# A change to a kernel

A Trainium2 kernel in raw Bass. Each change is traced through the code before it is run; then its result is given, and at the end why.

## The inputs

From the reference program:

~~~python
D_MODEL = 2048
BATCH = 1
SEQ = 256
DEPTH = 2
N_A = (DEPTH + 1) // 2
N_B = DEPTH - N_A
D_RNN = D_MODEL
LRU_BLOCK = 256
N_BLK = D_RNN // LRU_BLOCK
CONV_W = 4
LRU_C = 8.0
N_HEADS = D_MODEL // 128
NOPE_D = 128
ROPE_D = 64
QK_D = NOPE_D + ROPE_D
V_D = 128
Q_LORA = 512
KV_LORA = 512
ROPE_THETA = 10000.0
Q_BLOCK = 128
D_FF = ((8 * D_MODEL // 3 + 255) // 256) * 256
NORM_EPS = 1e-6
kernel_name = "yoco_rglru_mla_hybrid"
_drawn_inputs = setup_inputs
def setup_inputs(seed: int = 0) -> dict:
    key = jax.random.key(seed)
    ks = jax.random.split(key, 32)
    f32 = jnp.float32
    def w(k, shape, fan_in):
        return jax.random.normal(k, shape, f32) * (fan_in ** -0.5)
    def gain(k, shape):
        return 1.0 + 0.02 * jax.random.normal(k, shape, f32)
    def bias(k, shape):
        return 0.02 * jax.random.normal(k, shape, f32)
    x = jax.random.normal(ks[0], (BATCH, SEQ, D_MODEL), f32)
    offset = jax.random.randint(ks[1], (BATCH, 1), 0, 1024, dtype=jnp.int32)
    positions = offset + jnp.arange(SEQ, dtype=jnp.int32)[None, :]
    u = jax.random.uniform(ks[2], (N_A, D_RNN), f32, minval=0.9, maxval=0.999)
    a0 = u ** (1.0 / LRU_C)
    lru_lambda = jnp.log(a0) - jnp.log1p(-a0)
    return {
        "x": x,
        "positions": positions,
        "norm_mix": gain(ks[3], (DEPTH, D_MODEL)),
        "norm_ffn": gain(ks[4], (DEPTH, D_MODEL)),
        "lru_w_in": w(ks[5], (N_A, D_MODEL, 2 * D_RNN), D_MODEL),
        "lru_b_in": bias(ks[6], (N_A, 2 * D_RNN)),
        "lru_conv_w": w(ks[7], (N_A, CONV_W, D_RNN), CONV_W),
        "lru_conv_b": bias(ks[8], (N_A, D_RNN)),
        "lru_w_gate": w(ks[9], (N_A, N_BLK, LRU_BLOCK, 2 * LRU_BLOCK), LRU_BLOCK),
        "lru_b_gate": bias(ks[10], (N_A, N_BLK, 2 * LRU_BLOCK)),
        "lru_lambda": lru_lambda,
        "lru_w_out": w(ks[11], (N_A, D_RNN, D_MODEL), D_RNN),
        "lru_b_out": bias(ks[12], (N_A, D_MODEL)),
        "kv_norm_in": gain(ks[13], (D_MODEL,)),
        "w_dkv": w(ks[14], (D_MODEL, KV_LORA + ROPE_D), D_MODEL),
        "kv_latent_norm": gain(ks[15], (KV_LORA,)),
        "w_ukv": w(ks[16], (KV_LORA, N_HEADS, NOPE_D + V_D), KV_LORA),
        "k_norm": gain(ks[17], (QK_D,)),
        "w_dq": w(ks[18], (N_B, D_MODEL, Q_LORA), D_MODEL),
        "q_latent_norm": gain(ks[19], (N_B, Q_LORA)),
        "w_uq": w(ks[20], (N_B, Q_LORA, N_HEADS, QK_D), Q_LORA),
        "q_norm": gain(ks[21], (N_B, QK_D)),
        "w_o": w(ks[22], (N_B, N_HEADS * V_D, D_MODEL), N_HEADS * V_D),
        "ffn_w_in": w(ks[23], (DEPTH, D_MODEL, 2 * D_FF), D_MODEL),
        "ffn_w_out": w(ks[24], (DEPTH, D_FF, D_MODEL), D_FF),
    }
def setup_inputs(seed=0):
    import zlib
    import numpy as np
    out = dict(_drawn_inputs(seed))
    spreads = {}
    factors = {'norm_mix': 4.633,
     'norm_ffn': 2.833,
     'lru_b_gate': 8.0,
     'kv_norm_in': 8.0,
     'kv_latent_norm': 8.0,
     'k_norm': 8.0,
     'q_latent_norm': 8.0,
     'q_norm': 8.0,
     'lru_b_out': 2.974}
    for name, (base, spread) in spreads.items():
        noise = np.random.default_rng([zlib.crc32(name.encode()), seed]).standard_normal(out[name].shape)
        drawn = base * np.exp(spread * noise) if base else spread * noise
        out[name] = __import__('jax').numpy.asarray(drawn.astype(out[name].dtype))
    for name, factor in factors.items():
        out[name] = (out[name] * factor).astype(out[name].dtype)
    return out
~~~

## The kernel

This version passes the check below. Parts that the changes do not touch are left out, as marked.

~~~python
from contextlib import ExitStack
import numpy as np
import concourse.bass as bass
from concourse import mybir
F32 = mybir.dt.float32
F32R = mybir.dt.float32r
I32 = mybir.dt.int32
ALU = mybir.AluOpType
ACT = mybir.ActivationFunctionType
AX = mybir.AxisListType
P = 128
SEQ = 256
NT = SEQ // P
D = 2048
KT = D // P
FF = 5632
W = 512
KC = 4
FB = FF // W
# ... lines 20 to 32 left out
C_LOUT = C_GEL + 16
C_UP0 = C_LOUT + 16
# ... lines 35 to 38 left out
C_WO = C_PAIR + 2 * PAIRS
C_UP1 = C_WO + 16
C_DOWN1 = C_UP1 + 8 * FB
CHUNKS = C_DOWN1 + 4 * FB
DOWN_C = (C_LOUT, C_DOWN0, C_WO, C_DOWN1)
DOWN_G = (4, 2 * FB, 4, 2 * FB)
DOWN_G0 = (0, 4, 4 + 2 * FB, 8 + 2 * FB)
HI0 = {"x": 0, "lru": 16, 0: 80, 1: 96, "mix": 112, 2: 128}
LO0 = {"x": 0, 0: 16, 1: 32, "mix": 48, 2: 64}
G_MIX0, G_FFN0, G_KV, G_MIX1, G_FFN1, G_CKV, G_CQ, G_KN, G_QN = 0, 16, 32, 48, 64, 80, 84, 88, 89
ROWS_A = 90
B_IN, CONV_W, CONV_B = 0, 32, 96
# ... lines 51 to 67 stand in the diff
    return 4 * g if g < 2 else 8 + 4 * (g % 2)
TWO_PI = (6.28125, float(np.floor((2 * np.pi - 6.28125) * 2 ** 20) / 2 ** 20))
TWO_PI += (float(2 * np.pi - sum(TWO_PI)),)
PI_DOWN = 3.1415925
def build_program(nc, a, out):
    x, positions = a["x"], a["positions"]
    ctx = ExitStack()
    with ctx:
        def sb(name, shape, dt=F32, stack=ctx):
            return stack.enter_context(nc.sbuf_tensor(name, shape, dt))
        def sem(name):
            return ctx.enter_context(nc.semaphore(name))
        h = sb("h", [P, NT, D])
        act = sb("act", [P, KT, 2, SEQ], F32R)
        act_hi, act_lo = (act[:, :, part, :] for part in range(2))
        with nc.sbuf_tensor("raw", [P, 4, KC, W], F32) as raw_t:
            pass
        raw_lo_t = sb("raw_lo", [P, 4, KC, W], F32R)
        w_hi_t = sb("w_hi", [P, 4, KC, W], F32R)
        with nc.sbuf_tensor("t_raw", [P, LO_TILES, W], F32) as t_raw:
            pass
        w_lo_t = sb("w_lo", [P, LO_TILES, W], F32R)
# ... lines 90 to 97 stand in the diff
        utmp = sb("utmp", [P, 4, 260])
        ident = sb("ident", [P, P])
        mask = sb("mask", [P, 3 * P])
# ... lines 101 to 113 left out
        with nc.sbuf_tensor("feat", [P, 4 * FB, SEQ], F32) as feat:
# ... lines 115 to 133 left out
        with ExitStack() as over:
            sb("feat_0_19", [P, 20, SEQ], F32, over)
            bout = sb("bout", [P, D], F32, over)
            rows = sb("rows", [P, 3, P], F32, over)
            sp = sb("sp", [P, 6, KT], F32, over)
            diag = sb("diag", [P, NT, P], F32, over)
# ... lines 140 to 147 stand in the diff
        cq = flat[:, 5 * SEQ:5 * SEQ + NT * Q_LORA].rearrange("p (t d) -> p t d", t=NT)
        gate_in = [gtmp[:, t, :].rearrange("p (a b) -> p a b", a=2) for t in range(NT)]
        gate_in += [utmp[:, 2 * t:2 * t + 2, 0:SEQ] for t in range(NT)]
# ... lines 151 to 155 left out
        SS_X, SS_D, SS_T, RS = 0, 2, 10, 12
# ... lines 157 to 161 left out
        w0_in = [sem(f"w0_in{kk}") for kk in range(KC - 1)]
# ... lines 163 to 170 left out
        w_hi_done = sem("w_hi_done")
        w_lo_done = sem("w_lo_done")
        chunk_used = sem("chunk_used")
# ... lines 174 to 194 left out
        rstd_done = sem("rstd_done")
        ms_done = sem("ms_done")
# ... lines 197 to 231 left out
        side_copied = sem("side_copied")
# ... lines 233 to 237 left out
        g_sum = sem("g_sum")
        g_sum_hi = sem("g_sum_hi")
# ... lines 240 to 245 stand in the diff
        p1_done = sem("p1_done")
        u_step = sem("u_step")
        u_done = sem("u_done")
        c_gate = sem("c_gate")
# ... lines 250 to 309 left out
        def _(sp_):
# ... lines 311 to 390 left out
        def col(row_tile, c):
            return cols[:, row_tile, c:c + 1]
        def stat(c, n=1):
            return stats[:, c:c + n]
        gain = {"x": G_MIX0, 0: G_FFN0, 1: G_KV, "mix": G_MIX1, 2: G_FFN1}
        def hT_bank(kind, b, q):
            return ps[((4, 5), (6, 7), (0, 2), (1, 3))[b][q // 2] if kind == 1 else 2 * b + q // 2]
        def hT_psum(kind, b, q):
            return hT_bank(kind, b, q)[:, (q % 2) * SEQ:(q % 2 + 1) * SEQ]
# ... lines 400 to 419 left out
        def gate_block_done(eng, n):
            if n % 2:
                eng.wait_ge(chunk_used, C_GATE + n // 2 + 1)
            else:
                eng.wait_ge(gate_half, n // 2 + 1)
        def source_ready(eng, d, g):
            if d == 0:
                eng.wait_ge(y_done, g + 1)
            elif d == 2:
                eng.wait_ge(o_done, 2 * g + 2)
            else:
                eng.wait_ge(gT_act, g % FB + (FB * (d // 2) + 1))
        def chunk_size(n):
            if C_DKV <= n < C_DQ:
                return 2 * DKV
# ... lines 435 to 451 stand in the diff
            banks = banks_of((half + d) % 2 == 1)[0]
            return banks if d % 2 else [banks[n] for n in (0, 2, 1, 3)]
# ... lines 454 to 458 left out
        def _(act):
            A = nc.scalar
            def split(m, s, of_pair=False):
# ... lines 462 to 465 left out
                if not (isinstance(m, int) and m == 0):
                    act.wait_ge(chunk_used, 4 * m + s - 3)
                A.activation(flat_chunk(w_hi, s, size), flat_chunk(raw, s, size), ACT.Copy).then_inc(w_hi_done, 1)
            def act_tiles(kind, b):
                if kind != "x":
                    act.wait_ge(hT_mm, kind * NB + b + 1)
                for q in range(4):
                    k = 4 * b + q
                    if kind == "x":
# ... lines 475 to 484 stand in the diff
                                     ACT.Copy).then_inc(hT_copied, 1)
            def squares(d, b):
# ... lines 487 to 493 left out
            def stationary(d, g, slot):
                source_ready(act, d, g)
                if d in (1, 3):
                    act.wait_ge(chunk_used, DOWN_C[d] + (2 * g - 2 if g >= 4 else 2 * g - 6))
                elif d == 2:
                    act.wait_ge(chunk_used, C_PAIR if g < 2 else DOWN_C[d] - (g == 2))
                else:
                    act.wait_ge(chunk_used, DOWN_C[d] - 3 + g)
                A.activation(act_hi[:, slot:slot + 4, :], feat[:, 4 * (g % FB):4 * (g % FB) + 4, :],
                             ACT.Copy).then_inc(st_hi, 1)
# ... lines 504 to 509 left out
            def split_sums(m, s, q, e, tiles=UP_TILES, g_no=None):
                b21, b12 = tiles[1], tiles[2]
                first = slice(0, b21 + 1, b21)
                act.wait_ge(chunk_used, 4 * m + s - 3)
                if g_no is not None:
                    act.wait_ge(g_sum, g_no + 1)
                    j = g_no % (2 * len(DOWN_SUMS)) % 3
                    A.activation(s_hi[:, j, :, :], s_raw[:, j, :, :], ACT.Copy).then_inc(g_sum_hi, 1)
                act.wait_ge(raw_in[s], 16 * m + 16)
                A.activation(w_hi[s][:, first, :], raw[s][:, first, :], ACT.Copy)
                A.activation(w_hi[s][:, 3, :], raw[s][:, 3, :], ACT.Copy)
                act.wait_ge(t_sum, 3 * q + 1)
                A.activation(sum_hi_tiles(e)[:, 0:2, :], sum_tiles(t_raw, e)[:, 0:2, :], ACT.Copy).then_inc(sum_hi, 1)
                act.wait_ge(t_sum, 3 * q + 2)
                A.activation(w_hi[s][:, b12, :], raw[s][:, b12, :], ACT.Copy).then_inc(sum_hi, 1)
                act.wait_ge(t_sum, 3 * q + 3)
                A.activation(sum_hi_tiles(e)[:, 2, :], sum_tiles(t_raw, e)[:, 2, :], ACT.Copy).then_inc(w_hi_done, 1)
# ... lines 527 to 535 left out
            def two_pass(f):
                d = 2 * f + 1
                c0 = DOWN_C[d]
                def p1_out(n, half):
                    act.wait_ge(chunk_used, c0 + n + 1)
                    act.wait_ge(h_shared, 2 * f + half)
                    A.activation(gtmp[:, 0, :], banks_of(half == 0)[1][0][:, :], ACT.Copy).then_inc(p1_done, 1)
# ... lines 543 to 579 left out
                        squares(d, 1)
                    split((DOWN_C[d] + n + 4) // 4, n % 4)
                into_next(d, DOWN_C[d] + KT)
# ... lines 583 to 598 stand in the diff
                        if u in (3, 4) and isinstance(i, int) and i == FB - 1:
                            stationary(d + 1, u - 3, act_slot(u - 3))
# ... lines 601 to 614 stand in the diff
                    if u == 3:
                        act.wait_ge(side_done, f + 1)
                        A.activation(s_hi, side, ACT.Copy).then_inc(side_hi, 1)
                    if u == 7:
                        act.wait_ge(chunk_used, c0 + 8)
                        act.wait_ge(rstd_done, d + 1)
# ... lines 621 to 632 stand in the diff
                act.wait_ge(w0_in[kk] if kk < KC - 1 else raw_in[0], 16)
                A.activation(w_hi[0][:, kk, :], raw[0][:, kk, :],
                             ACT.Copy).then_inc(w_hi_done if kk == KC - 1 else w0_hi, 1)
            def first_tile(k):
                act.wait_ge(xT_mm, k + 1)
                A.activation(act_hi[:, k, :], xT_psum(0, k), ACT.Copy,
                             scale=col(0, gain["x"] + k)).then_inc(act_hi_done, 1)
            def half_split(s, half):
                act.wait_ge(raw_in[s] if half else half_in[s], 16)
                two = slice(2 * half, 2 * half + 2)
                A.activation(w_hi[s][:, two, :], raw[s][:, two, :],
                             ACT.Copy).then_inc(w_hi_done if half else half_hi, 1)
# ... lines 645 to 660 left out
            def rec_hi_block(n):
# ... lines 662 to 666 left out
                A.activation(rec_split[:, n % 4, 0, :, :], feat[:, 2 * n:2 * n + 2, :], ACT.Copy).then_inc(rec_hi, 1)
            for n in range(C_REC, C_GATE):
                j = n // 4
                if n == 5:
                    act.wait_ge(lam_done, 1)
                    A.activation(sp[:, 1, :], sp[:, 0, :], ACT.Exp, scale=-1.0).then_inc(lam_exp, 1)
# ... lines 673 to 696 left out
            def decay_tiles(k0):
# ... lines 698 to 703 left out
                for k in range(k0, k0 + 4):
                    A.activation(feat[:, 32 + k % 8, :], feat[:, 16 + k, :], ACT.Exp,
                                 scale=decay[:, 0, k:k + 1]).then_inc(a_done, 1)
# ... lines 707 to 710 left out
                for k in range(k0, k0 + 4):
                    A.activation(feat[:, 16 + k, :], feat[:, 16 + k, :], ACT.Tanh,
                                 scale=decay[:, 1, k:k + 1]).then_inc(tanh_done, 1)
# ... lines 714 to 743 left out
            for j in range(8):
# ... lines 745 to 750 left out
                for k in (2 * j, 2 * j + 1):
                    A.activation(act_hi[:, k, :], feat[:, k, :], ACT.Copy,
                                 scale=col(0, G_MIX1 + k)).then_inc(act_hi_done, 1)
                if j == 7:
                    act.wait_ge(rstd_done, 2)
                    act.wait_ge(act_lo_done, LO0["mix"] + 16)
                    for t in range(NT):
                        for hf in range(2):
                            A.activation(ckr[:, t, hf * HALF:(hf + 1) * HALF], ps[4 + 2 * hf + t][:, 0:HALF], ACT.Copy,
                                         scale=stat(RS + 4 + t)).then_inc(ckr_done, 1)
# ... lines 761 to 769 left out
            def latent_hi(i, g0):
                act.wait_ge(cT_mm, i + 1)
                for q in range(LT):
                    A.activation(act_hi[:, 4 * i + q, :], latent_psum(i, q), ACT.Copy,
                                 scale=col(0, g0 + q)).then_inc(c_hi, 1)
# ... lines 775 to 786 left out
            def pair(m, u, live=True, mid=True, old=True, first=False, group=None):
# ... lines 788 to 813 left out
                if mid:
                    act.wait_ge(t_mm, p)
                    A.activation(knT[:, :, :].rearrange("p e s -> p (e s)"), ps[4][:, :], ACT.Copy, scale=col(0, G_KN))
                    A.activation(qnT[:, :, :].rearrange("p e s -> p (e s)"), ps[5][:, :], ACT.Copy,
                                 scale=col(0, G_QN)).then_inc(t_act, 1)
# ... lines 819 to 829 left out
                if old:
                    act.wait_ge(o_mm, p - 1)
                    A.activation(feat[:, bass.ds(2 * p - 4, 2), :], ps[7][:, :].rearrange("p (e s) -> p e s", e=2),
                                 ACT.Copy).then_inc(o_done, 1)
# ... lines 834 to 852 left out
        def _(dve):
            V = nc.vector
            def split(m, s, of_pair=False, to=w_lo):
# ... lines 856 to 858 left out
                dve.wait_ge(w_hi_done, 4 * m + s + 1)
                V.tensor_tensor(flat_chunk(to, s, size), flat_chunk(raw, s, size),
                                flat_chunk(w_hi, s, size).bitcast(F32), ALU.subtract).then_inc(w_lo_done, 1)
            def lo_tile(k, src, g):
                return V.scalar_tensor_tensor(out=act_lo[:, k, :], in0=src, scalar=g,
                                              in1=act_hi[:, k, :].bitcast(F32), op0=ALU.mult, op1=ALU.subtract)
            def act_tiles(kind, b):
                for q in range(4):
                    k = 4 * b + q
                    if kind == "x":
                        dve.wait_ge(act_hi_done, k + 1)
                    elif q % 2 == 0:
# ... lines 871 to 878 stand in the diff
                dve.wait_ge(st_hi, n)
# ... lines 880 to 891 stand in the diff
                V.tensor_tensor(t4, b12, b21, ALU.add).then_inc(t_sum, 1)
            def split_sums(m, s, q, e):
                dve.wait_ge(sum_hi, 2 * q + 1)
                V.tensor_tensor(sum_tiles(w_lo_t, e)[:, 0:2, :], sum_tiles(t_raw, e)[:, 0:2, :],
                                sum_hi_tiles(e)[:, 0:2, :].bitcast(F32), ALU.subtract)
                dve.wait_ge(sum_hi, 2 * q + 2)
                dve.wait_ge(t_sum, 3 * q + 3)
                V.tensor_tensor(flat_chunk(raw_lo, s, KC * W), flat_chunk(raw, s, KC * W),
                                flat_chunk(w_hi, s, KC * W).bitcast(F32), ALU.subtract)
                dve.wait_ge(w_hi_done, 4 * m + s + 1)
                V.tensor_tensor(sum_tiles(w_lo_t, e)[:, 2, :], sum_tiles(t_raw, e)[:, 2, :],
                                sum_hi_tiles(e)[:, 2, :].bitcast(F32), ALU.subtract).then_inc(w_lo_done, 1)
            def shared_add(shared, n_p1, n_done):
                n = 2 * n_p1
                dve.wait_ge(p1_done, n_p1 + 1)
                V.tensor_tensor(mix[:, 0, :], gtmp[:, 0, :], shared[2][:, :], ALU.add).then_inc(u_step, 1)
                dve.wait_ge(u_step, n + 1)
                V.tensor_tensor(gtmp[:, 1, :], mix[:, 0, :], shared[3][:, :], ALU.add).then_inc(u_step, 1)
                dve.wait_ge(u_step, n + 2)
                V.tensor_tensor(mix[:, 1, :], gtmp[:, 1, :], shared[1][:, :], ALU.add)
                V.tensor_tensor(mix[:, 0, :], mix[:, 0, :], shared[1][:, :], ALU.add).then_inc(u_done, 1)
                dve.wait_ge(u_done, n_done + 1)
            def down_sums(f, n):
                d, g_no = 2 * f + 1, down_sum_no(n)
                v, o, j = n % PASS_UNITS, 2 * len(DOWN_SUMS) * f + g_no, g_no % 3
                m, s = (DOWN_C[d] + n) // 4, n % 4
                dve.wait_ge(gT_act, FB * f + v // 2 + 1)
                dve.wait_ge(chunk_used, 4 * m + s - 3)
                a11, a21 = feat[:, 2 * v, 0:P], feat[:, 2 * v, P:SEQ]
                a12, a22 = feat[:, 2 * v + 1, 0:P], feat[:, 2 * v + 1, P:SEQ]
                V.tensor_tensor(s_raw[:, j, 0, :], a22, a21, ALU.subtract).then_inc(g_sum_step, 1)
                V.tensor_tensor(s_raw[:, j, 2, :], a11, a21, ALU.subtract)
                dve.wait_ge(g_sum_step, 2 * o + 1)
                V.scalar_tensor_tensor(out=s_raw[:, j, 1, :], in0=s_raw[:, j, 0, :], scalar=-1.0, in1=a11,
                                       op0=ALU.mult, op1=ALU.subtract).then_inc(g_sum_step, 1)
                dve.wait_ge(g_sum_step, 2 * o + 2)
                V.tensor_tensor(s_raw[:, j, 3, :], a12, s_raw[:, j, 1, :], ALU.add).then_inc(g_sum, 1)
                sums(m, s, down_unit_no(f, n), g_no % 2, DOWN_TILES)
# ... lines 930 to 942 left out
            def results_to_h(d, half, units):
                result = pass_banks(d, half)
# ... lines 945 to 983 left out
            def two_pass(f):
# ... lines 985 to 996 left out
                for n in range(DOWN_UNITS - 4):
# ... lines 998 to 1006 left out
                    if n + 4 < DOWN_UNITS and down_sum(n + 4):
                        down_sums(f, n + 4)
# ... lines 1009 to 1012 left out
                    into_next(d, DOWN_C[d] + DOWN_UNITS, PASS_UNITS)
            def up(f, c0, d):
# ... lines 1015 to 1029 stand in the diff
                    dve.wait_ge(chunk_used, 8 * i + (c0 + 8))
                    for t in range(NT):
                        V.tensor_tensor(gtmp[:, t, :], gtmp[:, t, :], result[2 * t][:, :], ALU.add).then_inc(c_gate, 1)
                    for t in range(NT):
                        k = V.tensor_tensor(mix[:, t, :], result[2 * t + 1][:, :], mix[:, t, :], ALU.subtract)
                    k.then_inc(r_done, 1)
                    dve.wait_ge(r_done, i + S_BLOCKS * f)
                    dve.wait_ge(silu_done, i + (FB * f + 1))
# ... lines 1038 to 1066 stand in the diff
                        V.tensor_tensor(side[:, :, 2, :], a11, a21, ALU.subtract).then_inc(u_done, 1)
                        dve.wait_ge(u_side, 2 * f + 1)
                        V.scalar_tensor_tensor(out=side[:, :, 1, :], in0=side[:, :, 0, :], scalar=-1.0, in1=a11,
                                               op0=ALU.mult, op1=ALU.subtract).then_inc(u_side, 1)
                        dve.wait_ge(u_side, 2 * f + 2)
                        V.tensor_tensor(side[:, :, 3, :], a12, side[:, :, 1, :], ALU.add).then_inc(side_done, 1)
                    if u == 4:
# ... lines 1074 to 1093 stand in the diff
                ins.then_inc(prep, 1)
                dve.wait_ge(prep, n_prep[0])
# ... lines 1096 to 1106 left out
            def columns(n, r, c0, c1, bank):
                dve.wait_ge(cols_mm, n)
                V.tensor_copy(cols[:, r, c0:c1], bank[:, c0:c1]).then_inc(cols_done, 1)
            def first_split(kk):
                if kk < KC - 1:
                    dve.wait_ge(w0_hi, kk + 1)
                else:
                    dve.wait_ge(w_hi_done, 1)
                V.tensor_tensor(w_lo[0][:, kk, :], raw[0][:, kk, :], w_hi[0][:, kk, :].bitcast(F32),
                                ALU.subtract).then_inc(w_lo_done if kk == KC - 1 else w0_lo, 1)
            def first_tile(k):
                dve.wait_ge(act_hi_done, k + 1)
                lo_tile(k, xT_psum(0, k), col(0, gain["x"] + k)).then_inc(act_lo_done, 1)
            def half_split(s, half):
                if half:
                    dve.wait_ge(w_hi_done, s + 1)
# ... lines 1123 to 1125 left out
                V.tensor_tensor(w_lo[s][:, two, :], raw[s][:, two, :], w_hi[s][:, two, :].bitcast(F32),
                                ALU.subtract).then_inc(w_lo_done if half else half_lo, 1)
# ... lines 1128 to 1421 left out
        def _(pool):
            G = nc.gpsimd
# ... lines 1424 to 1441 left out
            def rstd(ss, rs, n, width, signal):
                step(G.tensor_scalar(stat(rs, n), stat(ss, n), 1.0 / width, EPS, ALU.mult, ALU.add))
                G.tensor_tensor(stat(rs, n), stat(rs, n), minus_half[:, 0:n], ALU.pow).then_inc(signal, 1)
            pool.wait_ge(w_lo_done, 2)
# ... lines 1446 to 1450 left out
            pool.dma_start(bout[:, :], a["lru_b_out"][0:1, :].broadcast_to([P, D])).then_inc(bout_in, 16)
            pool.wait_ge(bout_in, 16)
            for t in range(NT):
                i = G.tensor_tensor(h[:, t, :], h[:, t, :], bout[:, :], ALU.add)
            i.then_inc(bout_added, 1)
            pool.wait_ge(sin_done, 1)
            for kind in range(2):
                for t in range(NT):
                    for half in range(2):
                        cut = slice(32 * half, 32 * half + 32)
                        other = slice(32 - 32 * half, 64 - 32 * half)
                        G.tensor_tensor(rope_c[:, kind, t, cut], ang[:, 7, t, :], rope_g[:, kind, cut], ALU.mult)
# ... lines 1463 to 1471 stand in the diff
            step(G.memset(qrT[0:ROPE, 1, :], 0.0))
            G.memset(stat(POOL_SLOT), 0.0).then_inc(qz_done, 1)
            pool.wait_ge(c_sq, 1)
            rstd(SS_C, RS_C, 2, KV_LORA, c_rstd)
            for t in range(NT):
                for e in range(2):
                    step(G.tensor_scalar(stat(SS_KR4 + 2 * t + e), stat(SS_KR + t), 1.0, QK * EPS, ALU.mult, ALU.add))
            pool.wait_ge(cq_sq, 2)
            rstd(SS_Q, RS_Q, 2, Q_LORA, c_rstd)
            with pool.Fori(0, PAIRS) as p:
                for n, (ss_ready, ss, more, rs, signal) in enumerate((
                        (k_ss, SS_K, SS_KR4, RS_K, k_rs), (q_ss, SS_QH, QK_EPS4, RS_QH, q_rs))):
                    pool.wait_ge(ss_ready, p + 1)
                    G.tensor_tensor(stat(rs, 4), stat(ss, 4), stat(more, 4), ALU.add).then_inc(pair_step, 1)
                    pool.wait_ge(pair_step, 4 * p + (2 * n + 1))
                    G.tensor_tensor(stat(rs, 4), stat(rs, 4), stat(INV_QK4, 4), ALU.mult).then_inc(pair_step, 1)
                    pool.wait_ge(pair_step, 4 * p + (2 * n + 2))
# ... lines 1489 to 1494 stand in the diff
            def products(outs, k, t_of, s, kk, c0, width, first, last):
                for t in range(NT):
                    hi, lo = (buf[:, k, t * P:(t + 1) * P] for buf in (act_hi, act_lo))
                    passes = ((hi, w_hi), (hi, w_lo), (lo, w_hi))
                    for n, (x_part, w_part) in enumerate(passes):
                        wp = t_of(w_part, s, kk)[:, c0:c0 + width]
                        i = T.matmul(outs[t], x_part, wp, start=first and n == 0, stop=last and n == 2)
                return i
            def chunk_rows(buf, s, kk):
                return buf[s][:, kk, :]
            def chunk(m, s, outs, k0, first, last, width=W, rows_of=chunk_rows, between=None, at=2, low_parts=0):
                pe.wait_ge(w_lo_done, 4 * m + s + 1)
# ... lines 1507 to 1512 left out
                i.then_inc(chunk_used, 1)
# ... lines 1514 to 1521 left out
            def transpose_g(n, banks):
                pe.wait_ge(g_done, n)
                for q in range(4):
                    for t in range(NT):
                        i = T.transpose(banks[q // 2][:, (q % 2) * SEQ + t * P:(q % 2) * SEQ + (t + 1) * P],
                                        gtmp[:, t, q * P:(q + 1) * P], ident[:, :])
                i.then_inc(gT_mm, 1)
# ... lines 1529 to 1534 left out
            def plain_unit(s, k0, result, first, last, ks=(0, 1), tiles=UP_TILES, lo=raw_lo, halves=(0, 1)):
                for kk in ks:
                    for t in range(NT):
                        for half in halves:
                            w = tuple(buf[s][:, tiles[2 * half + kk], :] for buf in (w_hi, lo))
                            i = product(result[2 * t + half], x_tile(k0 + kk, t), w, first and kk == 0,
                                        last and kk == 1)
                return i
# ... lines 1543 to 1551 left out
            def sum_unit(s, e, j, k0, result, shared, first, last, gT_needed, tiles=UP_TILES):
                own = [tuple(buf[s][:, n, :] for buf in (w_hi, raw_lo)) for n in tiles]
                t1, t3, t4 = ((sum_hi_tiles(e)[:, n, :], sum_tiles(w_lo_t, e)[:, n, :]) for n in range(3))
                s1, s2, s3, s4 = ((s_hi[:, j, r, :], s_lo[:, j, r, :]) for r in range(4))
                b11, b21, t2, b22 = own
                product(result[0], x_tile(k0 + 1, 0), b21, False, False)
                product(result[2], x_tile(k0 + 1, 1), t4, False, False)
                product(result[1], s4, b22, False, False)
                product(shared[2], s2, t2, first, last)
                product(shared[3], s3, t3, first, last)
                if first:
                    pe.wait_ge(gT_act, gT_needed)
# ... lines 1564 to 1583 stand in the diff
                        e.then_inc(chunk_used, 1)
                for u in range(8):
                    pe.wait_ge(act_lo_done, LO0[d] + max(8, 2 * u + 2))
                    pe.wait_ge(w_lo_done, c0 + u + 1)
# ... lines 1588 to 1596 stand in the diff
                for n in units:
                    if half == 0:
                        pe.wait_ge(w_lo_done, DOWN_C[d] + n + 1)
                    i = plain_unit(n, tile_of(d, 0, n), pass_banks(d, 0), n == 0, False, tiles=DOWN_TILES, lo=w_lo, halves=(half,))
                    if half:
                        i.then_inc(chunk_used, 1)
            def projection_unit(d, n, between=None):
                half, v = divmod(n, KT // 2)
                s, k0, result = n % 4, tile_of(d, half, v), pass_banks(d, half)
# ... lines 1606 to 1612 left out
                pe.wait_ge(w_lo_done, DOWN_C[d] + n + 1)
# ... lines 1614 to 1624 left out
                i.then_inc(chunk_used, 1)
# ... lines 1626 to 1628 left out
            def two_pass(f):
                d = 2 * f + 1
                for n in range(DOWN_UNITS):
                    half, v = divmod(n, PASS_UNITS)
                    result, shared = banks_of(half == 0)
                    s, k0 = n % 4, act_slot(n // 2) + 2 * (n % 2)
                    if v == 0:
                        pe.wait_ge(u_done, (FB + 2) * f + FB + half)
# ... lines 1637 to 1868 left out
def kernel(**inputs):
# ... lines 1870 to 1880 left out
    result = run_bass_kernel_spmd(nc, [feeds], core_ids=[0])
    return result.results[0]["out"]
~~~

## The check

Each version is built for the chip and then run in the instruction-level simulator with its race detector on. The run must end, and the outputs must be finite and agree with the reference within bounds. A version can fail by a data race, a semaphore race, a deadlock, NaN or inf, wrong values, a read of memory that it has not written, or a refusal by the build. The simulator fills memory that was never written with NaN and refuses most reads of bytes that still belong to an earlier tile.

## Change 1, to the kernel above

~~~diff
--- before.py
+++ after.py
@@ -51,17 +51,24 @@
 ROWS_B = 112
 B_GATE, LAM = 0, 32
 ROWS_C = 48
-LO_TILES = 18
 LO_AT = (0, 10, 6, 14)
 SIDE_AT = 12
-S_UNITS = (2, 4, 6)
+UP_SUMS = ((2, 4, 6), (2, 3, 5, 6))
+UP_PLACE = ({2: 1, 4: 0, 6: 1}, {2: 0, 3: 1, 5: 0, 6: 1})
+SIDE_UNITS = (2, 3, 4, 5, 6)
+SIDES = len(SIDE_UNITS)
+LO_TILES = SIDE_AT + 2 * SIDES
+FIRST_SUM, LAST_SUM = 2, 6
 S_BLOCKS = FB - 1
 PASS_UNITS = 2 * FB
 DOWN_UNITS = 2 * PASS_UNITS
 DOWN_SUMS = (2, 5, 7, 10, 12, 15, 17)
 UP_TILES, DOWN_TILES = (0, 1, 2, 3), (0, 2, 1, 3)
 SUM_BLOCKS = S_BLOCKS + 2
-SUMS = len(S_UNITS) * S_BLOCKS + 2 * len(DOWN_SUMS)
+POOL_UNITS = 2 * (FB - 2)
+TWO_BLOCKS = len(UP_SUMS[0]) + len(UP_SUMS[1])
+UP_TOTAL = TWO_BLOCKS * S_BLOCKS // 2
+SUMS = UP_TOTAL + 2 * len(DOWN_SUMS)
 def wo_slot(g):
     return (4 * g + 8) % KT
 def act_slot(g):
@@ -90,8 +97,8 @@
         raw, raw_lo, w_hi = ([t[:, s, :, :] for s in range(4)] for t in (raw_t, raw_lo_t, w_hi_t))
         w_lo = [w_lo_t[:, LO_AT[s]:LO_AT[s] + KC, :] for s in range(4)]
         def side_tiles(t, r):
-            return t[:, SIDE_AT + 3 * r:SIDE_AT + 3 * r + 3, :].rearrange("p a n -> p (a n)").rearrange(
-                "p (j r c) -> p j r c", j=3, r=4)
+            return t[:, SIDE_AT + SIDES * r:SIDE_AT + SIDES * (r + 1), :].rearrange("p a n -> p (a n)").rearrange(
+                "p (j r c) -> p j r c", j=SIDES, r=4)
         s_hi, s_lo = side_tiles(w_lo_t, 0), side_tiles(w_lo_t, 1)
         s_raw = side_tiles(t_raw, 1)
         gtmp = sb("gtmp", [P, NT, W])
@@ -140,8 +147,9 @@
             ones = sb("ones", [P, P], F32, over)
         feat = sb("feat_all", [P, 4 * FB, SEQ])
         flat = feat[:, :, :].rearrange("p a b -> p (a b)")
-        side_a = feat[:, 32:38, :].rearrange("p (j k) s -> p j k s", j=3)
-        side = feat[:, 38:44, :].rearrange("p a s -> p (a s)").rearrange("p (j r c) -> p j r c", j=3, r=4)
+        side_a = feat[:, 44 - 4 * SIDES:44 - 2 * SIDES, :].rearrange("p (j k) s -> p j k s", j=SIDES)
+        side = feat[:, 44 - 2 * SIDES:44, :].rearrange("p a s -> p (a s)").rearrange(
+            "p (j r c) -> p j r c", j=SIDES, r=4)
         mix = utmp[:, :, :].rearrange("p a b -> p (a b)")[:, 0:2 * W].rearrange("p (t w) -> p t w", t=NT)
         xn = flat[:, 0:NT * D].rearrange("p (t d) -> p t d", t=NT)
         ckr = flat[:, 0:NT * DKV].rearrange("p (t d) -> p t d", t=NT)
@@ -240,6 +248,7 @@
         g_sum_lo = sem("g_sum_lo")
         bank_done = sem("bank_done")
         h_shared = sem("h_shared")
+        pool_lo = sem("pool_lo")
         out_ready = sem("out_ready")
         t_sum = sem("t_sum")
         sum_hi = sem("sum_hi")
@@ -435,17 +444,24 @@
             return KC * 2 * QK if C_PAIR <= n < C_WO and n % 2 else KC * W
         def flat_chunk(buf, s, size):
             return buf[s].rearrange("p k n -> p (k n)")[:, 0:size]
-        def is_sum(i, u):
-            return u in S_UNITS and not (isinstance(i, int) and i in (0, FB))
-        def unit_no(f, i, u):
-            return 3 * i + (SUMS * f - 3 + S_UNITS.index(u))
+        def block_after(at):
+            return (0, 0) if at is None else (at[0], 1) if at[1] == 0 else (at[0] + 1, 0)
+        def is_sum(at, u):
+            return at is not None and u in UP_SUMS[at[1]]
+        def unit_no(f, at, u):
+            j, par = at
+            return TWO_BLOCKS * j + (SUMS * f + par * len(UP_SUMS[0]) + UP_SUMS[par].index(u))
+        def odd_tiles(buf, s):
+            return buf[s][:, 1:KC:2, :]
+        def pool_lo_needed(f, i, u):
+            return 2 * i + (POOL_UNITS * f + u - 3)
         def down_sum(n):
             return n % PASS_UNITS in DOWN_SUMS
         def down_sum_no(n):
             half, v = divmod(n, PASS_UNITS)
             return len(DOWN_SUMS) * half + DOWN_SUMS.index(v)
         def down_unit_no(f, n):
-            return SUMS * f + 3 * S_BLOCKS + down_sum_no(n)
+            return SUMS * f + UP_TOTAL + down_sum_no(n)
         def banks_of(odd):
             return (ps[4:8], ps[0:4]) if odd else (ps[0:4], ps[4:8])
         def pass_banks(d, half):
@@ -475,10 +491,10 @@
                         act.wait_ge(xT_mm, k + 1)
                     A.activation(act_hi[:, k, :], xT_psum(b, q) if kind == "x" else hT_psum(kind, b, q), ACT.Copy,
                                  scale=col(0, gain[kind] + k)).then_inc(act_hi_done, 1)
-                    if kind in (0, 2) and b and q == 1:
+                    if kind in (0, 2) and q % 2 and k // 2 in SIDE_UNITS:
                         for n in range(2):
-                            i = A.activation(side_a[:, b - 1, n, :], hT_psum(kind, b, n), ACT.Copy,
-                                             scale=col(0, gain[kind] + 4 * b + n))
+                            i = A.activation(side_a[:, SIDE_UNITS.index(k // 2), n, :], hT_psum(kind, b, q - 1 + n),
+                                             ACT.Copy, scale=col(0, gain[kind] + k - 1 + n))
                         i.then_inc(side_copied, 1)
                     if kind == 1 and q % 2:
                         A.activation(feat[:, k - 1:k + 1, :].rearrange("p a b -> p (a b)"), hT_bank(1, b, q)[:, :],
@@ -583,16 +599,19 @@
             def up(f, c0, d):
                 def silu(t, src):
                     return A.activation(gtmp[:, t, :], src, ACT.Silu, scale=stat(RS + 2 * (d + 1) + t))
-                def following(i, u):
-                    i, u = i + u // 4, (u + 4) % 8
+                def following(i, at, u):
+                    if u >= 4:
+                        i, at = i + 1, block_after(at)
+                    u = (u + 4) % 8
                     if isinstance(i, int) and i == FB:
                         down_split(f, u)
-                    elif is_sum(i, u):
-                        split_sums(2 * i + ((c0 + u) // 4), u % 4, unit_no(f, i, u), u % 4 // 2)
+                    elif is_sum(at, u):
+                        split_sums(2 * i + ((c0 + u) // 4), u % 4, unit_no(f, at, u), UP_PLACE[at[1]][u])
                     else:
                         split(2 * i + ((c0 + u) // 4), u % 4)
-                def body(i, odd):
-                    result, shared = banks_of(odd)
+                def body(j, par):
+                    i, at = 2 * j + (1 + par), (j, par)
+                    result, shared = banks_of(par == 0)
                     for u in range(8):
                         if u == 0:
                             gT_out(i - 1, i + FB * f, shared[0:2])
@@ -601,14 +620,14 @@
                         if u == 6:
                             act.wait_ge(chunk_used, 8 * i + (c0 + 7))
                             A.activation(gtmp[:, 0, :], shared[0][:, :], ACT.Copy).then_inc(p1_done, 1)
-                            following(i, 5)
+                            following(i, at, 5)
                         if u == 7:
                             for t in range(NT):
                                 act.wait_ge(c_gate, 2 * i + (2 * S_BLOCKS * f - 1 + t))
                                 k = silu(t, gtmp[:, t, :])
                             k.then_inc(silu_done, 1)
                         if u != 5:
-                            following(i, u)
+                            following(i, at, u)
                 for u in range(8):
                     if u == 1:
                         act_tiles(d, 3)
@@ -621,12 +640,12 @@
                         for t in range(NT):
                             k = silu(t, ps[2 * t][:, :])
                         k.then_inc(silu_done, 1)
-                    following(0, u)
+                    following(0, None, u)
                 with act.Fori(0, S_BLOCKS // 2 - 1) as j:
-                    body(2 * j + 1, True)
-                    body(2 * j + 2, False)
-                body(FB - 2, True)
-                body(FB - 1, False)
+                    body(j, 0)
+                    body(j, 1)
+                body(S_BLOCKS // 2 - 1, 0)
+                body(S_BLOCKS // 2 - 1, 1)
             dst, src = vec_loads[0]
             act.dma_start(dst, src, allow_slow_non_contiguous=True).then_inc(vec_in, 16)
             def first_split(kk):
@@ -871,8 +890,8 @@
                         dve.wait_ge(act_hi_done, HI0[kind] + k + 2)
                         if kind == 1:
                             dve.wait_ge(hT_copied, k // 2 + 1)
-                        elif b and q == 0:
-                            dve.wait_ge(side_copied, 3 * (kind // 2) + b)
+                        elif k // 2 in SIDE_UNITS:
+                            dve.wait_ge(side_copied, SIDES * (kind // 2) + SIDE_UNITS.index(k // 2) + 1)
                     lo_tile(k, xT_psum(b, q) if kind == "x" else hT_psum(kind, b, q),
                             col(0, gain[kind] + k)).then_inc(act_lo_done, 1)
             def stationary(g, slot, n):
@@ -880,12 +899,13 @@
                 V.tensor_tensor(act_lo[:, slot:slot + 4, :], feat[:, 4 * (g % FB):4 * (g % FB) + 4, :],
                                 act_hi[:, slot:slot + 4, :].bitcast(F32), ALU.subtract).then_inc(st_lo, 1)
             def sums(m, s, q, e, tiles=UP_TILES):
-                b11, b21, b12, b22 = (raw[s][:, n, :] for n in tiles)
+                _, b21, b12, b22 = (raw[s][:, n, :] for n in tiles)
                 dve.wait_ge(raw_in[s], 16 * m + 16)
                 dve.wait_ge(chunk_used, 4 * m + s - 3)
                 t13, t4 = sum_tiles(t_raw, e)[:, 0:2, :], sum_tiles(t_raw, e)[:, 2, :]
-                V.tensor_tensor(t13[:, 0, :], b11, b12, ALU.add)
-                V.tensor_tensor(t13[:, 1, :], b12, b22, ALU.add).then_inc(t_sum, 1)
+                first = raw[s][:, tiles[0]:tiles[2] + 1:tiles[2] - tiles[0], :]
+                second = raw[s][:, tiles[2]:tiles[3] + 1:tiles[3] - tiles[2], :]
+                V.tensor_tensor(t13, first, second, ALU.add).then_inc(t_sum, 1)
                 dve.wait_ge(t_sum, 3 * q + 1)
                 V.tensor_tensor(b12, t13[:, 0, :], b22, ALU.add).then_inc(t_sum, 1)
                 dve.wait_ge(t_sum, 3 * q + 2)
@@ -1015,15 +1035,21 @@
                 def gated(t, src):
                     return V.scalar_tensor_tensor(out=gtmp[:, t, :], in0=src, scalar=stat(RS + 2 * (d + 1) + t),
                                                   in1=gtmp[:, t, :], op0=ALU.mult, op1=ALU.mult)
-                def following(i, u):
-                    i, u = i + u // 4, (u + 4) % 8
+                def following(i, at, u):
+                    if u >= 4:
+                        i, at = i + 1, block_after(at)
+                    u = (u + 4) % 8
                     m, s = 2 * i + ((c0 + u) // 4), u % 4
                     if isinstance(i, int) and i == FB:
                         down_split(f, u)
-                    elif is_sum(i, u):
-                        if u != S_UNITS[0]:
-                            sums(m, s, unit_no(f, i, u), s // 2)
-                        split_sums(m, s, unit_no(f, i, u), s // 2)
+                    elif u < 2 and not (isinstance(i, int) and i == 1):
+                        dve.wait_ge(w_hi_done, 4 * m + s + 1)
+                        V.tensor_tensor(raw_lo[s][:, 0:KC:2, :], raw[s][:, 0:KC:2, :],
+                                        w_hi[s][:, 0:KC:2, :].bitcast(F32), ALU.subtract).then_inc(w_lo_done, 1)
+                    elif is_sum(at, u):
+                        if u != FIRST_SUM:
+                            sums(m, s, unit_no(f, at, u), UP_PLACE[at[1]][u])
+                        split_sums(m, s, unit_no(f, at, u), UP_PLACE[at[1]][u])
                     else:
                         split(m, s, to=raw_lo)
                 def result_out(i, result):
@@ -1038,29 +1064,32 @@
                     for t in range(NT):
                         k = gated(t, mix[:, t, :])
                     k.then_inc(g_done, 1)
-                def body(i, odd):
-                    result, shared = banks_of(odd)
+                def body(j, par):
+                    i, at = 2 * j + (1 + par), (j, par)
+                    result, shared = banks_of(par == 0)
                     for u in range(8):
                         if u in (3, 4) and isinstance(i, int) and i == FB - 1:
                             stationary(u - 3, act_slot(u - 3), DOWN_G0[d + 1] + u - 2)
                         if u == 6:
                             shared_add(shared, i + (SUM_BLOCKS * f - 1), i + (FB + 2) * f)
-                            following(i, 5)
+                            following(i, at, 5)
                             if isinstance(i, int) and i == FB - 1:
-                                down_sums(f, S_UNITS[0])
+                                down_sums(f, DOWN_SUMS[0])
                             else:
-                                sums(2 * i + (c0 // 4 + 2), 2, unit_no(f, i + 1, 2), 1)
+                                after = block_after(at)
+                                sums(2 * i + (c0 // 4 + 2), 2, unit_no(f, after, FIRST_SUM),
+                                     UP_PLACE[after[1]][FIRST_SUM])
                             continue
                         if u == 7:
                             result_out(i, result)
-                            following(i, 6)
+                            following(i, at, 6)
                         if u != 5:
-                            following(i, u)
+                            following(i, at, u)
                 for u in range(8):
                     if u == 1:
                         act_tiles(d, 3)
                     if u == 2:
-                        dve.wait_ge(side_copied, 3 * f + 3)
+                        dve.wait_ge(side_copied, SIDES * (f + 1))
                         a11, a21 = side_a[:, :, 0, 0:P], side_a[:, :, 0, P:SEQ]
                         a12, a22 = side_a[:, :, 1, 0:P], side_a[:, :, 1, P:SEQ]
                         V.tensor_tensor(side[:, :, 0, :], a22, a21, ALU.subtract).then_inc(u_side, 1)
@@ -1074,20 +1103,20 @@
                         dve.wait_ge(side_hi, f + 1)
                         V.tensor_tensor(s_lo, side, s_hi.bitcast(F32), ALU.subtract).then_inc(side_lo, 1)
                     if u == 6:
-                        sums(c0 // 4 + 2, 2, unit_no(f, 1, 2), 1)
+                        sums(c0 // 4 + 2, 2, unit_no(f, (0, 0), FIRST_SUM), UP_PLACE[0][FIRST_SUM])
                         continue
                     if u == 7:
                         dve.wait_ge(chunk_used, c0 + 8)
                         dve.wait_ge(silu_done, FB * f + 1)
                         gated(0, ps[1][:, :])
                         gated(1, ps[3][:, :]).then_inc(g_done, 1)
-                        following(0, 6)
-                    following(0, u)
+                        following(0, None, 6)
+                    following(0, None, u)
                 with dve.Fori(0, S_BLOCKS // 2 - 1) as j:
-                    body(2 * j + 1, True)
-                    body(2 * j + 2, False)
-                body(FB - 2, True)
-                body(FB - 1, False)
+                    body(j, 0)
+                    body(j, 1)
+                body(S_BLOCKS // 2 - 1, 0)
+                body(S_BLOCKS // 2 - 1, 1)
             n_prep = [0]
             def step(ins):
                 n_prep[0] += 1
@@ -1463,9 +1492,21 @@
                         i = G.tensor_tensor(rope_s[:, kind, t, cut], ang[:, 6 - half, t, :], rope_g[:, kind, other],
                                             ALU.mult)
             i.then_inc(rope_done, 1)
-            for d in (0, 1):
-                pool.wait_ge(ms_done, d + 1)
-                rstd(SS_T, RS + 2 * (d + 1), 2, D, rstd_done)
+            def low_halves(f, c0):
+                with pool.Fori(1, FB - 1) as i:
+                    for u in range(2):
+                        pool.wait_ge(w_hi_done, 8 * i + (c0 + 8 + u + 1))
+                        if u == 0:
+                            pool.wait_ge(p1_done, i + SUM_BLOCKS * f)
+                        else:
+                            pool.wait_ge(c_gate, 2 * i + (2 * S_BLOCKS * f - 1))
+                        G.tensor_tensor(odd_tiles(raw_lo, u), odd_tiles(raw, u), odd_tiles(w_hi, u).bitcast(F32),
+                                        ALU.subtract).then_inc(pool_lo, 1)
+            pool.wait_ge(ms_done, 1)
+            rstd(SS_T, RS + 2, 2, D, rstd_done)
+            low_halves(0, C_UP0)
+            pool.wait_ge(ms_done, 2)
+            rstd(SS_T, RS + 4, 2, D, rstd_done)
             pool.wait_ge(st_lo, DOWN_G0[2])
             pool.wait_ge(rstd_done, 2)
             step(G.memset(qrT[ROPE:P, 0, :], 0.0))
@@ -1489,6 +1530,7 @@
                     G.tensor_tensor(stat(rs, 4), stat(rs, 4), minus_half[:, 0:4], ALU.pow).then_inc(signal, 1)
             pool.wait_ge(ms_done, 3)
             rstd(SS_T, RS + 6, 2, D, rstd_done)
+            low_halves(1, C_UP1)
         @block.tensor
         def _(pe):
             T = nc.tensor
@@ -1564,20 +1606,24 @@
                 product(shared[0], x_tile(k0, 0), b11, first, last)
                 return product(shared[1], s1, t1, first, last)
             def up(f, c0, d):
-                def body(i, odd):
-                    result, shared = banks_of(odd)
+                def body(j, par):
+                    i, at = 2 * j + (1 + par), (j, par)
+                    result, shared = banks_of(par == 0)
                     for u in range(8):
                         if u == 0:
                             pe.wait_ge(u_done, i + (FB + 2) * f)
-                        if u == S_UNITS[0]:
+                        if u == FIRST_SUM:
                             pe.wait_ge(side_lo, f + 1)
                         pe.wait_ge(w_lo_done, 8 * i + (c0 + u + 1))
-                        if u in S_UNITS:
-                            e = sum_unit(u % 4, u % 4 // 2, S_UNITS.index(u), 2 * u, result, shared,
-                                         u == S_UNITS[0], u == S_UNITS[-1], i + FB * f)
-                        elif u == 1:
-                            plain_unit(u, 2 * u, result, False, False, (0,))
-                            transpose_g(i + FB * f, shared[0:2])
+                        if u in UP_SUMS[par]:
+                            e = sum_unit(u % 4, UP_PLACE[par][u], SIDE_UNITS.index(u), 2 * u, result, shared,
+                                         u == FIRST_SUM, u == LAST_SUM, i + FB * f)
+                        elif u < 2:
+                            plain_unit(u, 2 * u, result, u == 0, False, (0,))
+                            if u == 1:
+                                transpose_g(i + FB * f, shared[0:2])
+                            if not (isinstance(i, int) and i == 1):
+                                pe.wait_ge(pool_lo, pool_lo_needed(f, i, u))
                             e = plain_unit(u, 2 * u, result, False, False, (1,))
                         else:
                             e = plain_unit(u % 4, 2 * u, result, u == 0, u == 7)
@@ -1588,9 +1634,11 @@
                     plain_unit(u % 4, 2 * u, ps[0:4], u == 0, u == 7).then_inc(chunk_used, 1)
                     if u < 2:
                         transpose_h(d, 2 + u)
-                with pe.Fori(0, S_BLOCKS // 2) as j:
-                    body(2 * j + 1, True)
-                    body(2 * j + 2, False)
+                body(0, 0)
+                body(0, 1)
+                with pe.Fori(1, S_BLOCKS // 2) as j:
+                    body(j, 0)
+                    body(j, 1)
             def tile_of(d, half, v):
                 return (2 * v + 8) % KT if d == 2 and half == 0 else 2 * v
             def half_units(d, half, units=(0, 1)):
~~~

### Trace

1. Hunks in order.
 - Constants: `UP_SUMS`, `UP_PLACE` and `SIDE_UNITS` are new. `SIDES` = 5, `LO_TILES` goes from 18 to 12 + 10 = 22, `POOL_UNITS` = 18, `TWO_BLOCKS` = 7, `UP_TOTAL` = 35, `SUMS` = 49.
 - `side_tiles`, `side_a`, `side`: five sides instead of three, in `w_lo_t`/`t_raw` and `feat`.
 - Semaphore `pool_lo` is added.
 - Helpers: `is_sum`, `unit_no`, `odd_tiles`, `pool_lo_needed`, `down_unit_no`.
 - ACT `act_tiles`: side copies for units 2 to 6. ACT `up`: (j, par) blocks.
 - DVE `act_tiles`: `side_copied` waits. DVE `sums`: two adds merged into one. DVE `up`: units 0 and 1 get only even tiles; sum places come from `UP_PLACE`.
 - Pool: `low_halves` for odd tiles, around the rstd work.
 - PE `up`: waits on `pool_lo`; block pair 1, 2 peeled from the loop.

2. Numbering. `unit_no` gives 7j + {0,1,2} for par 0 and 7j + 3 + {0..3} for par 1. Five pairs give 0 to 34, and the down sums follow at 35 to 48. Each sum makes three `t_sum` and two `sum_hi` increments; the merged add still makes one. The counts are contiguous for f = 0 and f = 1.

3. Side buffers. `side_tiles(t, 0)` is tiles 12 to 17 exclusive and `side_tiles(t, 1)` is 17 to 22, each 5·512 = 2560 floats = 5·4·128. `side_a` is feat 24 to 34 and `side` is 34 to 44. Shapes agree. Units 2 to 6 are k = 4,5 up to 12,13. The ACT copies occur at odd q, and the DVE waits `SIDES * (kind // 2) + index + 1`: 1 to 5, then 6 to 10. The final wait is `SIDES * (f + 1)`. These match. For the down phase, `s_raw` has j = 0 to 2 of five, which fits.

4. Merged add. UP_TILES (0,1,2,3): `first` is 0:3:2 = tiles 0, 2 and `second` is 2:4:1 = tiles 2, 3. This gives b11+b12 and b12+b22, as before. DOWN_TILES (0,2,1,3): `first` is 0:2:1 = tiles 0, 1 and `second` is 1:4:2 = tiles 1, 3. Also right. Both inputs use the same partitions.

5. Pool handoff. `pool.Fori(1, FB - 1)` has i = 1 to 9 and serves blocks 2 to 10: 18 increments per f. For i = 1, u = 0 the wait is `w_hi_done` ≥ c0 + 17, which is the split of unit 0 in block 2. PE needs 2i + 18f + u − 3: block 2 gives 1 and 2, block 10 gives 17 and 18. For f = 1 the first is 19. Block 1 is peeled on PE as an int and skips the wait, while DVE uses the full `split(..., to=raw_lo)` there. DVE writes tiles 0:4:2 and Pool 1:4:2, which are disjoint. `raw` and `raw_lo` overlay each other exactly, so the update is in place. PE reads odd tiles only after `pool_lo` and increments `chunk_used` after those reads, so refilling the slot waits for Pool. Pool's extra waits on `p1_done` and `c_gate` concern block i, which needs nothing from Pool's work on block i + 1. No cycle appears.

6. Sum places. Sequence of (unit, place): par 0 is 2:1, 4:0, 6:1; par 1 is 2:0, 3:1, 5:0, 6:1. `sums` frees its place only by `dve.wait_ge(chunk_used, 4 * m + s - 3)`, which says that the chunk four earlier was consumed. Does every reuse lie at least four chunks apart?
 - Par 1 unit 6 to next par 0 unit 2: distance 4, closes.
 - Par 0 unit 4 to par 1 unit 2: distance 6. Par 0 unit 6 to par 1 unit 3: distance 5. Both close.
 - Par 1 unit 2 to unit 5, both place 0: distance 3. Unit 3 to unit 6, both place 1: distance 3.

7. Following block 2 (j = 0, par = 1). DVE slot u = 1 calls `following(i, at, 1)`, so unit 5. `n = 8i + c0 + 5`; the wait is chunk count 8i + c0 + 2, meaning units 0 and 1 are used. DVE then writes `t13` in `sum_tiles(t_raw, 0)`, the bytes that overlay `sum_tiles(w_lo_t, 0)`. PE's unit 2 reads `sum_tiles(w_lo_t, 0)` for t1, t3 and t4, and its completion would be count 8i + c0 + 3. The other printed DVE waits before that point (among them `w_hi_done` for units up to 4, `raw_in`, `t_sum`) do not concern unit 2's reads. Nothing printed orders the write after those reads. In the old code, units 2 and 6 on place 1 were four apart. If the kernel is built, this is a data race. The left-out loads of `raw` need only free slot 1, which was unit 1's; whether they wait longer is not printed.

8. Space, in bytes per partition, since `LO_TILES` grows by four tiles of 2048 = 8192.
 - `h` 2·2048·4 = 16384.
 - `act` 16·2·256·4 = 32768.
 - `raw_lo` 32768 (shares `raw`'s place).
 - `w_hi` 32768.
 - `w_lo` 22·512·4 = 45056 (was 36864; shares `t_raw`'s place).
 - `gtmp` 4096, `utmp` 4·260·4 = 4160, `ident` 512, `mask` 1536.
 - `feat_all` 44·256·4 = 45056.
 Running sums: 49152, 81920, 114688, 159744, 163840, 168000, 168512, 170048, 215104.

9. Do any of these share space? `raw` and `t_raw` are exited before their successors are allocated, and are counted once. `feat` and the `over` set give way to `feat_all`, counted once. The others are entered on `ctx` and live together. The Trainium skill's SBUF page gives 224 KiB active less a 16 KiB DMA-descriptor scratch, about 208 KiB = 212992. Printed tensors alone exceed it by 2112 bytes. `cols`, `stats` and others in left-out lines only add. Before the change the printed sum was 206912, with 6080 left for those, which agrees with a passing build. Growth of 8192 exceeds 6080 on any content of the left-out lines. The only escape would be a smaller scratch set where the core object is made, in left-out lines; the kernel does issue `pool.dma_start`, which uses that scratch.

10. Remaining places. The Pool subtract has SBUF operands only and is legal there. PE's `u == 0` path starts with kk = 0 and continues with kk = 1 unstarted, so accumulation is right. Banks by `par == 0` equal the former odd blocks.

11. Ranking. The allocation overflow is met first, while tensors are placed, before any instruction runs. Behind it stands the race on the sum places: unit 5 over unit 2, and unit 6 over unit 3, in every par 1 block. If the scratch were smaller than stated, the race would be the failure instead. The forecast is that the build refuses the kernel for lack of SBUF space; passing looks very unlikely either way.

Verdict before the run: the build refuses it (chance of passing: 4 in 100).

### Result

The version failed with a data race.

~~~text
RaceCondition: Single-core race (core 0)
WRITE(t_raw) without proper synchronization with prior op READ(w_lo) which is PE instruction #2129, but this WRITE is only synchronized with PE instructions through #2109.
Prior Instruction I-8662 :  PE Matmult out=[dt.float32@bank5_set:[[512, 128], [1, 512]]] in=[dt.float32r@w_lo_set:[[11264, 128], [1, 512]], dt.float32r@w_lo_set+6144:[[11264, 128], [1, 128]]] start_tensor_calc=False stop_tensor_calc=False tile_size=(128, 128) tile_position=(0, 0) 
Current Instruction I-4090 : DVE TensorTensor wait:S[chunk_used]>=R[DVE_tmp_4087] out=[dt.float32@t_raw_set:[[11264, 128], [1, 1024]]] in=[dt.float32@raw_set+2048:[[8192, 128], [1024, 2], [1, 512]], dt.float32@raw_set+3072:[[8192, 128], [1, 1024]]] op=AluOpType.add  update:S[t_sum]++1
~~~

## Trying a fix

Steps 6 and 7 found this. The write takes `raw_set+2048` and `+3072`, slot 1, hence unit 5; the read pairs `w_lo_set+6144`, tile 12, with place 0 into bank 5, `product(shared[1], s1, t1)` of unit 2. Unit 5 must wait for unit 2, unit 6 for unit 3.

~~~diff
--- before.py
+++ after.py
@@ -1048,4 +1048,6 @@
                                         w_hi[s][:, 0:KC:2, :].bitcast(F32), ALU.subtract).then_inc(w_lo_done, 1)
                     elif is_sum(at, u):
+                        if at[1] == 1 and u in (5, 6):
+                            dve.wait_ge(chunk_used, 4 * m + s - 2)
                         if u != FIRST_SUM:
                             sums(m, s, unit_no(f, at, u), UP_PLACE[at[1]][u])
~~~

The wait becomes 8i + c0 + 3 for unit 5 and 8i + c0 + 4 for unit 6, so units 2 and 3 have released their places. ACT's high parts follow `t_sum` and inherit this. PE's unit 2 needs only `gT_act` and low parts issued before the new wait, so no cycle appears. All other reuses are at least four chunks apart. Tensors and counts stay the same. The remaining risk is a later fault in the Pool halves, the move to the down phase, or the second `up`. Chance of passing: 82 in 100.

The patched version passed the check.

The run confirms that the build and simulator accept the added order; the patched version was not run on a chip, and the second wait was not tested alone. The patch cures the fault. It gives up one chunk of lead for the sums of units 5 and 6 in par 1 blocks. A third sum place might be another mend; it was not tried. The forecast's "needs only `gT_act` and low parts" omits `pe.wait_ge(u_done, i + (FB + 2) * f)`, met before unit 0. It also does not name the `pool_lo` waits inside units 0 and 1; the `w_hi_done`, `p1_done` and `c_gate` increments that Pool needs for them do not depend on the new wait of the same block, so they add no cycle.

## Why change 1 failed

The deciding rule is in the code: `dve.wait_ge(chunk_used, 4 * m + s - 3)` frees a sum place only when its last user lies at least four chunks back. Before the change, `S_UNITS = (2, 4, 6)` with place `s // 2` kept the same place at least four chunks apart.

A chip could be harmed too (not run): the Trainium skill's architecture overview says the engines run in parallel and unsynchronized access is a real hazard.

The trace in hindsight. Steps 6 and 7 reached the reported pair with the right counts. Steps 9 and 11 spoiled the forecast. The sums of steps 8 and 9 recount correctly: 215104 bytes after, 206912 before. But step 9 took "about 208 KiB" as the builder's limit, although it named the escape itself, a smaller scratch, and step 11 still ranked overflow first. The build placed the tensors, so that limit did not hold here; 215104 is below the 229376 active bytes of the same page. Why more than 212992 was usable is not printed.

Step 9's "agrees with a passing build" was not checked. Of the 6080 bytes left, `ang` takes 512 elements, `cols` 384, and `x_scale`, `rope_c` and `rope_s` 256 elements each. At 4 bytes that is 6656, over the limit already. That doubt should have put the certain missing order first.

The second pair, unit 6 over unit 3, was never reported by a run; the patched version orders it too. Among the up blocks, step 6 omitted two reuses, par 0 unit 2 to 6 (distance 4) and par 1 unit 5 to par 0 unit 4 (distance 7); both close.

To carry over. When a change alters which units share a rotating scratch place, measure the distance between successive users of each place against the count the writer waits for. Do not rank a space overflow above a proven missing wait when the usable limit depends on a scratch setting that is not printed.
